# A change to a kernel

A Trainium2 kernel in raw Bass. Each change is traced through the code before it is run; then its result is given, and at the end why.

## The inputs

From the reference program:

~~~python
D_MODEL = 1024
BATCH = 1
SEQ = 512
DEPTH = 2
CTX_LEN = 256
GRID_W = 64
Q_BLOCK = 128
RET_CHUNK = 128
ROPE_BASE = 10000.0
NORM_EPS = 1e-6
N_MOD = 6
RET_HEADS = 4
RET_DK = 128
RET_DV = 256
RET_DECAY_START = 5.0
RET_BWD_OFFSET = 0.5
MLA_HEADS = 8
MLA_Q_RANK = 256
MLA_KV_RANK = 256
MLA_NOPE = 64
MLA_ROPE = 32
MLA_V = 128
GQA_HEADS = 8
GQA_KV_HEADS = 2
GQA_HD = 128
FFN_HIDDEN = ((8 * D_MODEL + 3 * 256 - 1) // (3 * 256)) * 256
RET_W = RET_HEADS * RET_DV
MLA_W = MLA_HEADS * MLA_V
GQA_W = GQA_HEADS * GQA_HD
N_BRANCH = 3
IN_SIZES = (
    RET_HEADS * RET_DK,
    RET_HEADS * RET_DK,
    RET_W,
    RET_W,
    MLA_Q_RANK,
    MLA_KV_RANK,
    MLA_ROPE,
    GQA_W,
    GQA_KV_HEADS * GQA_HD,
    GQA_KV_HEADS * GQA_HD,
    N_BRANCH * D_MODEL,
)
IN_DIM = sum(IN_SIZES)
kernel_name = 'hybrid_ret_mla_gqa_dit_trunk'
_drawn_inputs = setup_inputs
def setup_inputs(seed: int = 0) -> dict:
    key = jax.random.key(seed)
    ks = jax.random.split(key, 22)
    f32 = jnp.float32
    D = D_MODEL
    def normal(k, shape, s=1.0):
        return jax.random.normal(k, shape, f32) * s
    def dense(k, shape, fan_in, gain=1.0):
        return jax.random.normal(k, shape, f32) * (gain * fan_in ** -0.5)
    def norm_gain(k, shape):
        return 1.0 + 0.02 * jax.random.normal(k, shape, f32)
    return {
        'x': normal(ks[0], (BATCH, SEQ, D)),
        'c': normal(ks[1], (BATCH, D)),
        'ctx': normal(ks[2], (BATCH, CTX_LEN, D)),
        'c_ctx': normal(ks[3], (D,)),
        'w_mod': dense(ks[4], (DEPTH, D, N_MOD * D), D, 0.5),
        'b_mod': normal(ks[5], (DEPTH, N_MOD * D), 0.02),
        'g_mix': norm_gain(ks[6], (DEPTH, D)),
        'w_in': dense(ks[7], (DEPTH, D, IN_DIM), D),
        'g_mla_q': norm_gain(ks[8], (DEPTH, MLA_Q_RANK)),
        'g_mla_kv': norm_gain(ks[9], (DEPTH, MLA_KV_RANK)),
        'w_mla_qb': dense(ks[10], (DEPTH, MLA_Q_RANK, MLA_HEADS * (MLA_NOPE + MLA_ROPE)), MLA_Q_RANK),
        'w_mla_kvb': dense(ks[11], (DEPTH, MLA_KV_RANK, MLA_HEADS * (MLA_NOPE + MLA_V)), MLA_KV_RANK),
        'g_gqa_q': norm_gain(ks[12], (DEPTH, GQA_HD)),
        'g_gqa_k': norm_gain(ks[13], (DEPTH, GQA_HD)),
        'w_ret_o': dense(ks[14], (DEPTH, RET_W, D), RET_W),
        'w_mla_o': dense(ks[15], (DEPTH, MLA_W, D), MLA_W),
        'w_gqa_o': dense(ks[16], (DEPTH, GQA_W, D), GQA_W),
        'w_out': dense(ks[17], (DEPTH, D, D), D),
        'g_ffn': norm_gain(ks[18], (DEPTH, D)),
        'w_ffn_in': dense(ks[19], (DEPTH, D, 2 * FFN_HIDDEN), D),
        'w_ffn_out': dense(ks[20], (DEPTH, FFN_HIDDEN, D), FFN_HIDDEN),
        'g_final': norm_gain(ks[21], (D,)),
    }
def setup_inputs(seed=0):
    import zlib
    import numpy as np
    out = dict(_drawn_inputs(seed))
    spreads = {}
    factors = {'g_mix': 8.0,
     'g_mla_q': 8.0,
     'g_mla_kv': 8.0,
     'w_mla_qb': 2.944,
     'g_gqa_q': 8.0,
     'g_gqa_k': 8.0,
     'g_ffn': 6.684,
     'g_final': 2.743}
    for name, (base, spread) in spreads.items():
        noise = np.random.default_rng([zlib.crc32(name.encode()), seed]).standard_normal(out[name].shape)
        drawn = base * np.exp(spread * noise) if base else spread * noise
        out[name] = jnp.asarray(drawn.astype(out[name].dtype))
    for name, factor in factors.items():
        out[name] = (out[name] * factor).astype(out[name].dtype)
    return out
~~~

## The kernel

This version passes the check below. Parts that the changes do not touch are left out, as marked.

~~~python
from contextlib import ExitStack
import numpy as np
import concourse.bass as bass
from concourse import mybir
F32 = mybir.dt.float32
F32R = mybir.dt.float32r
ALU = mybir.AluOpType
ACT = mybir.ActivationFunctionType
AX = mybir.AxisListType
P = 128
D = 1024
LAT = 512
CTX = 256
TOK = LAT + CTX
DEPTH = 2
KT = D // P
# ... lines 17 to 19 left out
RET_HEADS, RET_DK, RET_DV = 4, 128, 256
MLA_HEADS, MLA_RANK, MLA_NOPE, MLA_ROPE, MLA_V = 8, 256, 64, 32, 128
MLA_QK = MLA_NOPE + MLA_ROPE
RKT = MLA_RANK // P
GQA_HEADS, GQA_KV, GQA_HD = 8, 2, 128
FFN = 2816
FT = FFN // P
# ... lines 27 to 35 stand in the diff
NCONST = 4
O_RQ = 0
O_RK = O_RQ + RET_HEADS * RET_DK
O_RV = O_RK + RET_HEADS * RET_DK
O_RG = O_RV + RET_HEADS * RET_DV
# ... lines 41 to 45 left out
O_GV = O_GK + GQA_KV * GQA_HD
O_GATE = O_GV + GQA_KV * GQA_HD
G_LAYER = 2 * KT + 2 * RKT + 2
G_FINAL = DEPTH * G_LAYER
NGAIN = G_FINAL + KT
DEC1 = LAT + 3 * P
DEC2 = LAT + P
DEC = DEC1 + DEC2
def add(a, b, times=1):
    out = dict(a)
    for name, n in b.items():
        out[name] = out.get(name, 0) + n * times
# ... lines 58 to 64 stand in the diff
LAG = {"s_rinv": 1, "s_pn": 1, "t_ready": 2, "t_hi": 2, "t_lo": 2, "y_ready": 2, "y_hi": 2, "y_lo": 2}
def attention(nq, first=0, last=0):
    out = {name: nq for name in ("s_ready", "s_max", "s_nm", "s_exp")}
    for name, lag in LAG.items():
        out[name] = (nq // 2 if name[0] == "y" else nq) + lag * (last - first)
# ... lines 70 to 75 left out
def plan():
    phases, now = [], {"f_lo": 2, "y_lo": 1, "m_add": 1}
    def phase(kind, layer, turns, per, once=(), **args):
        nonlocal now
        once = dict(once)
        phases.append(dict(kind=kind, layer=layer, turns=turns, per=per, base=dict(now), once=once, **args))
        now = add(add(now, once), per, turns)
    for layer in range(DEPTH):
        full = layer < DEPTH - 1
        nt = TOK if full else LAT
        nq = nt // P
        units = 8 if full else 6
# ... lines 88 to 92 left out
        phase("mods", layer, 0, {}, {"mod": 1 + layer}, gains=range(1 + layer))
        summed = {"sq_used": 1, "n_std": 1, "n_rstd": 1, "n_diag": 1, "n_bc": 1}
        if layer:
            phase("summed", layer, 0, {}, summed, nt=TOK)
        phase("norm", layer, 0, {}, norm, nt=TOK, first=True)
        phase("mla_in", layer, 0, {}, total(
            {"chunk": 6, "free0": 3, "free1": 2, "v_stat": 2, "v_std": 2, "v_rstd": 2,
# ... lines 100 to 126 stand in the diff
        phase("out", layer, KT // 2, total({"chunk": 2, "free0": 1, "free1": 1}, sums, *[VECTOR] * (2 * nmod)),
              nt=nt, kt=KT, mod=2, nmod=nmod, j0=5 * KT, home=0, sums=True)
        if layer == 0:
            phase("mods", layer, 0, {}, {"mod": 1}, gains=(1,))
        phase("summed", layer, 0, {}, summed, nt=nt)
        phase("norm", layer, 0, {}, norm, nt=nt, first=False)
        for g, (t0, n) in enumerate(GROUPS):
            phase("ffn", layer, n // 2, {"chunk": 4, "free0": 2, "free1": 2, "f_hi": 2, "f_lo": 2},
                  nt=nt, paired=g == 0)
            nmod = 2 - 2 * layer
# ... lines 137 to 148 left out
    def __init__(self, ph, i=0, end=False):
# ... lines 150 to 152 left out
    def v(self, name, k=0):
        per = self.per.get(name, 0)
        at = self.base.get(name, 0) + k
        return at + self.i * per if per else at
# ... lines 157 to 160 left out
class Tiles:
    def __init__(self, at, ka, nq, first):
        self.at, self.ka, self.nq, self.first = at, ka, nq, first
    def v(self, name, m):
        n = self.nq // 2 if name[0] == "y" else self.nq
        return self.at.v(name, self.ka * n + m + 1 + (0 if self.first else LAG.get(name, 0)))
    def steps(self, last):
# ... lines 168 to 170 left out
    def prob(self, m):
# ... lines 172 to 184 left out
def build(nc, a):
    ctx = ExitStack()
    with ctx:
# ... lines 188 to 190 left out
        def sem(name):
            if name not in sems:
                sems[name] = ctx.enter_context(nc.semaphore(name))
            return sems[name]
        at = (nc.sbuf_base + 31) // 32 * 32
# ... lines 196 to 198 left out
        at = (nc.sbuf_base + 31) // 32 * 32
        early = nc.alloc_sbuf_tensor_at("early", [P, EARLY, CH], F32, offset=at)
        hh, hl = sb("hh", [P, KT, TOK], F32R), sb("hl", [P, KT, TOK], F32R)
        at = (nc.sbuf_base + 31) // 32 * 32
        yh, yl = sb("yh", [P, KT, TOK], F32R), sb("yl", [P, KT, TOK], F32R)
        side = nc.alloc_sbuf_tensor_at("side", [P, KT, TOK], F32, offset=at)
        raw = sb("raw", [P, 2, CH])
        wh, wl = sb("wh", [P, 2, CH], F32R), sb("wl", [P, 2, CH], F32R)
        kh, kl = sb("kh", [P, TOK], F32R), sb("kl", [P, TOK], F32R)
        qh, ql = sb("qh", [P, TOK], F32R), sb("ql", [P, TOK], F32R)
        q2h, q2l = sb("q2h", [P, TOK], F32R), sb("q2l", [P, TOK], F32R)
        vh, vl = sb("vh", [P, 2, TOK], F32R), sb("vl", [P, 2, TOK], F32R)
        tmp = sb("tmp", [P, 3, TOK])
        prob = sb("prob", [P, 4, TOK])
        pth, ptl = sb("pth", [P, 6, 2 * P], F32R), sb("ptl", [P, 6, 2 * P], F32R)
        rope = sb("rope", [P, 2, LAT])
        at = (nc.sbuf_base + 31) // 32 * 32
        fence = sb("fence", [P, DEC + 8])
        dec = nc.alloc_sbuf_tensor_at("dec", [P, DEC], F32, offset=at)
# ... lines 218 to 237 left out
        def home(kind, i, k=0):
# ... lines 239 to 244 left out
        def pair(slot):
            return ps[:, 2 * BANK * slot:2 * BANK * slot + TOK]
# ... lines 247 to 252 left out
        FOLD = (6 * BANK, 7 * BANK)
        vh_f = vh[:, :, :].rearrange("p a b -> p (a b)")
# ... lines 255 to 262 stand in the diff
        @block.sync
        def _(sp):
# ... lines 265 to 277 left out
        def _(act):
            def split(at, k):
                s = at.slot(k)
                act.wait_ge(sem(f"raw_in{s}"), at.half(k) * 16)
                used = at.v("chunk", k - 1)
                if not isinstance(used, int) or used > 0:
                    act.wait_ge(sem("product"), used)
                act.activation(wh[:, s, :], raw[:, s, :], ACT.Copy).then_inc(sem("w_hi"), 1)
            def plain(at, kc, slot, dst, rows=P, nt=TOK):
                act.wait_ge(sem("product"), at.v("chunk", kc + 1))
                act.activation(dst[0:rows, 0:nt], pair(slot)[0:rows, 0:nt], ACT.Copy).then_inc(sem("e_hi"), 1)
            def std(at, k, nt, n, rows=P):
                act.wait_ge(sem("v_stat"), at.v("v_stat", k + 1))
                act.activation(tmp[0:rows, 2, 0:nt], pair(AUX)[0:rows, 0:nt], ACT.Sqrt, bias=eps[0:rows, :],
                               scale=1.0 / n).then_inc(sem("v_std"), 1)
            def roped(at, kc, kv, kf, slot, dst, rows, r0, nt, scale=1.0, before=lambda: None):
                act.wait_ge(sem("product"), at.v("chunk", kc + 1))
                act.wait_ge(sem("v_lo"), at.v("v_lo", kv))
                act.activation(tmp[0:rows, 0, 0:nt], pair(slot)[0:rows, 0:nt], ACT.Copy,
                               scale=scale).then_inc(sem(f"free{slot}"), 1)
                before()
                act.wait_ge(sem("v_full"), at.v("v_full", kf + 1))
                act.activation(dst[r0:rows, 0:nt], tmp[r0:rows, 0, 0:nt], ACT.Copy).then_inc(sem("v_hi"), 1)
# ... lines 301 to 305 left out
            def attend(at, ka, nt, scale, home, fill=lambda n: None, first=False, last=False):
                c = Tiles(at, ka, nt // P, first)
                for n in range(c.steps(last)):
                    if n < c.nq:
# ... lines 310 to 315 left out
                        act.activation(prob[:, c.prob(n), 0:w], ps[:, s0:s0 + w], ACT.Exp, bias=nm[:, n:n + 1],
                                       scale=scale(n), accum_out=rs[:, n:n + 1]).then_inc(sem("s_exp"), 1)
# ... lines 318 to 321 left out
                    if c.has(m):
                        st = c.span(m)
                        act.wait_ge(sem("t_ready"), c.v("t_ready", m))
                        act.activation(pth[:, 0:st, (m % 2) * P:(m % 2) * P + P],
                                       ps[:, TRANS:TRANS + st * P].rearrange("p (s q) -> p s q", q=P),
                                       ACT.Copy).then_inc(sem("t_hi"), 1)
            def y_hi(c, b, home):
                col = 2 * P * (b % (c.nq // 2))
# ... lines 330 to 348 stand in the diff
                q, pieces, k, v = mla_steps(nt // P, raws)
                ck = c0 + 1 + raws
                def fill(n):
                    if query and n == q:
                        split(at, c0 + 1)
                        act.wait_ge(sem("product"), at.v("chunk", c0 + 1))
                        act.wait_ge(sem("v_lo"), at.v("v_lo", kp))
                        act.activation(tmp[:, 0, 0:nt], pair(0)[:, 0:nt], ACT.Copy).then_inc(sem("free0"), 1)
                    for j, steps in enumerate(pieces):
# ... lines 358 to 364 stand in the diff
                    if query and n == k:
                        act.wait_ge(sem("k_ready"), at.v("k_ready", kp + 1))
                        act.activation(keys[par][0][0:MLA_NOPE, :], pair(0)[0:MLA_NOPE, :], ACT.Copy).then_inc(
# ... lines 368 to 373 left out
            def gqa_query(at, c0, f0, kq, kg, par, nt, layer, raws=GQA_RAWS, query=True):
                col = layer * G_LAYER + 2 * KT + 2 * RKT
                qs, pieces = gqa_steps(nt // P, raws)
                def fill(n):
# ... lines 378 to 382 left out
                    if query and n == qs[-1]:
                        act.wait_ge(sem("product"), at.v("chunk", c0 + 1))
                        act.wait_ge(sem("v_lo"), at.v("v_lo", kq))
                        act.activation(tmp[:, 0, 0:nt], pair(0)[:, 0:nt], ACT.Copy, scale=gains[:, col:col + 1])
                        act.activation(tmp[:, 2, 0:nt], pair(0)[:, 0:nt], ACT.Square).then_inc(sem("free0"), 1)
                    if query and n == 2:
                        act.wait_ge(sem("v_stat"), at.v("v_stat", kq + 1))
                        act.activation(qsc[:, par, 0:nt // P], ps[:, QSUM:QSUM + nt // P], ACT.Sqrt,
                                       bias=eps[:, :], scale=1.0 / GQA_HD).then_inc(sem("v_std"), 1)
                    if query and n == 3:
                        act.wait_ge(sem("v_full"), at.v("v_full", kq + 1))
                        act.activation(queries[par][0][:, 0:nt], tmp[:, 0, 0:nt], ACT.Copy).then_inc(
# ... lines 395 to 401 stand in the diff
                    sem("m_in"), 16)
            def mod_row(at, km):
                act.wait_ge(sem("m_prod"), at.v("m_prod", km + 1))
                act.activation(tmp[:, 2, (km % 2) * P:(km % 2 + 1) * P], ps[:, ROW:ROW + P],
                               ACT.Copy).then_inc(sem("m_row"), 1)
            def root(at, n, dst, src):
                if at.v("chunk") < NCHUNK:
# ... lines 409 to 429 left out
            for ph in PHASES:
# ... lines 431 to 466 left out
                            act.wait_ge(sem("product"), at.v("chunk", 2 * j + k + 1))
                            if j:
                                act.wait_ge(sem("v_lo"), at.v("v_lo", 2))
# ... lines 470 to 478 left out
                                           ACT.Copy).then_inc(sem("v_hi"), 1)
# ... lines 480 to 483 left out
                        sem("v_hi"), 1)
                elif kind in ("mla_first", "gqa_first"):
                    head, scale = heads(ph)
# ... lines 487 to 491 left out
                elif kind in ("mla", "gqa"):
                    head, scale = heads(ph)
# ... lines 494 to 500 left out
                elif kind in ("mla_last", "gqa_last"):
                    head, scale = heads(ph)
                    attend(at, 0, nt, scale(1), home(kind, MLA_HEADS // 2 - 1, 1),
                           head(at, 0, 0, 0, 0, 0, query=False), last=True)
                elif kind == "gqa_in":
                    act.wait_ge(sem("free1"), at.v("free1"))
                    act.dma_start(rope[:, :, :], a["rope"][0]).then_inc(sem("tab_in"), 16)
                    for j in range(GQA_KV):
                        split(at, 2 * j + 1)
                        act.wait_ge(sem("product"), at.v("chunk", 2 * j + 1))
                        act.wait_ge(sem("v_lo"), at.v("v_lo", j))
                        act.activation(tmp[:, 0, :], pair(0)[:, :], ACT.Copy)
                        act.activation(tmp[:, 1, :], pair(0)[:, :], ACT.Square).then_inc(sem("free0"), 1)
                        split(at, 2 * j + 2)
                        act.wait_ge(sem("product"), at.v("chunk", 2 * j + 2))
                        act.activation(prob[:, 0, :], pair(1)[:, :], ACT.Copy).then_inc(sem("free1"), 1)
                        std(at, j, TOK, GQA_HD)
                        act.wait_ge(sem("vt"), at.v("vt", j + 1))
                        act.activation(vh[:, j, :], pair(1)[:, :], ACT.Copy).then_inc(sem("vt_hi"), 1)
                        act.wait_ge(sem("v_full"), at.v("v_full", j + 1))
# ... lines 521 to 527 stand in the diff
                            if ph["nmod"]:
                                mod_load(2 * i + (ph["j0"] + k))
                            split(t, k + 1)
                            act.wait_ge(sem("g_in"), t.v("g_in", k + 1) * 16)
# ... lines 532 to 538 stand in the diff
                    act.wait_ge(sem("v_lo"), at.v("v_lo"))
                    load_gate(at, 0, ph["g0"])
                    with act.Fori(0, turns - 1) as i:
                        turn(i)
                    turn(turns - 1, last=True)
                elif kind == "ret":
                    act.wait_ge(sem("free1"), at.v("free1"))
                    split(at, 1)
                    def turn(i, last=False):
                        t = At(ph, i)
                        act.dma_start(dec[:, :], a["dec"][bass.ds(i, 1)].rearrange("a p n -> (a p) n")).then_inc(
# ... lines 550 to 576 stand in the diff
                            act.wait_ge(sem("rs_sd"), t.v("rs_sd", u + 1))
                            if u >= 3:
                                act.wait_ge(sem("rs_used"), t.v("rs_used", u - 2))
                            act.activation(pth_f[:, (u % 3) * LAT:(u % 3) * LAT + w], prob[:, u % 3, 0:w],
                                           ACT.Copy).then_inc(sem("rs_hi"), 1)
                        act.wait_ge(sem("rs_used"), t.v("rs_used", units))
                        for e in range(2):
# ... lines 584 to 590 stand in the diff
                        for e in range(2):
                            act.wait_ge(sem("v_full"), t.v("v_full", 3 + e))
                            act.activation(yh[:, bass.ds(2 * i + e, 1), 0:nt], prob[:, e, 0:nt],
                                           ACT.Copy).then_inc(sem("v_hi"), 1)
# ... lines 595 to 598 left out
                    act.wait_ge(sem("mg_add"), at.v("mg_add"))
# ... lines 600 to 633 left out
                            act.wait_ge(sem("product"), t.v("chunk", 2 * k + 1))
                            act.wait_ge(sem("free1"), t.v("free1", k - 1))
                            act.activation(tmp[:, k, 0:nt], pair(0)[:, 0:nt], ACT.Silu).then_inc(sem("free0"), 1)
                            split(t, 2 * k + 2)
                            act.wait_ge(sem("free1"), t.v("free1", k + 1))
# ... lines 639 to 650 left out
        def _(dve):
            def split(at, k):
                s = at.slot(k)
                dve.wait_ge(sem("w_hi"), at.v("chunk", k + 1))
                dve.tensor_tensor(wl[:, s, :], raw[:, s, :], wh[:, s, :].bitcast(F32), ALU.subtract).then_inc(
                    sem("w_lo"), 1)
# ... lines 657 to 664 left out
            def roped(at, kv, kp, slot, kfree, hi, lo, r0, nt):
                dve.wait_ge(sem(f"free{slot}"), at.v(f"free{slot}", kfree))
                cosine(at, r0)
                sine(at, kp, r0)
                dve.wait_ge(sem("v_full"), at.v("v_full", kv[1] + 1))
                dve.wait_ge(sem("v_hi"), at.v("v_hi", kv[0] + 1))
                dve.tensor_tensor(lo[r0:P, 0:nt], tmp[r0:P, 0, 0:nt], hi[r0:P, 0:nt].bitcast(F32),
                                  ALU.subtract).then_inc(sem("v_lo"), 1)
# ... lines 673 to 718 left out
                                  ALU.add).then_inc(sem("v_full"), 1)
            def query_lo(at, kv, par, nt):
                dve.wait_ge(sem("v_full"), at.v("v_full", kv + 1))
                dve.wait_ge(sem("v_hi"), at.v("v_hi", kv + 1))
                dve.tensor_tensor(queries[par][1][:, 0:nt], tmp[:, 0, 0:nt],
                                  queries[par][0][:, 0:nt].bitcast(F32), ALU.subtract).then_inc(
                    sem("v_lo"), 1)
# ... lines 726 to 731 left out
                        dve.wait_ge(sem("free0"), at.v("free0", f0 + 1))
# ... lines 733 to 756 left out
                        dve.wait_ge(sem("free0"), at.v("free0", f0 + 1))
# ... lines 758 to 778 left out
                                  ALU.add).then_inc(sem("m_add"), 1)
# ... lines 780 to 786 left out
            for ph in PHASES:
# ... lines 788 to 794 left out
                                      ALU.add).then_inc(sem("m_add"), 1)
                elif kind == "mods":
                    dve.wait_ge(sem("m_add"), at.v("m_add"))
# ... lines 798 to 854 left out
                            dve.wait_ge(sem("v_hi"), at.v("v_hi", 2 * j + k + 1))
                            dve.tensor_tensor(ranks[:, j, 1, k, 0:nt_j], tmp[:, k, 0:nt_j],
                                              ranks[:, j, 0, k, 0:nt_j].bitcast(F32), ALU.subtract).then_inc(
                                sem("v_lo"), 1)
# ... lines 859 to 864 left out
                    dve.wait_ge(sem("v_hi"), at.v("v_hi", 6))
                    dve.tensor_tensor(k2l[rows, :], tmp[rows, 0, :], k2h[rows, :].bitcast(F32),
                                      ALU.subtract).then_inc(sem("v_lo"), 1)
                elif kind in ("mla_first", "gqa_first"):
                    head, scale = heads(ph)
# ... lines 870 to 874 left out
                elif kind in ("mla", "gqa"):
                    head, scale = heads(ph)
# ... lines 877 to 883 left out
                elif kind in ("mla_last", "gqa_last"):
                    head, scale = heads(ph)
                    attend(at, 0, nt, scale(1), home(kind, MLA_HEADS // 2 - 1, 1),
                           head(at, 0, 0, 0, 0, 0, query=False), last=True)
                elif kind == "gqa_in":
                    tabs += 1
                    dve.wait_ge(sem("tab_in"), 16 * tabs)
                    for j in range(GQA_KV):
# ... lines 892 to 894 left out
                        col = g0 + 2 * KT + 2 * RKT + 1
# ... lines 896 to 903 left out
                elif kind == "merge":
                    with dve.Fori(0, turns) as i:
                        t = At(ph, i)
                        for k in range(2):
                            split(t, k + 1)
                            dve.wait_ge(sem("g_sig"), t.v("g_sig", k + 1))
                            dve.wait_ge(sem("product"), t.v("chunk", k + 1))
                            z = xz[:, bass.ds(2 * i + k, 1), 0:nt]
                            dve.tensor_tensor(z if ph["first"] else prob[:, k:k + 1, 0:nt],
                                              pair(k)[:, 0:nt].unsqueeze(1), tmp[:, k:k + 1, 0:nt],
                                              ALU.mult).then_inc(sem(f"free{k}"), 1)
                            if not ph["first"]:
                                dve.wait_ge(sem(f"free{k}"), t.v(f"free{k}", 1))
                                dve.tensor_tensor(z, z, prob[:, k:k + 1, 0:nt], ALU.add).then_inc(sem("mg_add"), 1)
                                dve.wait_ge(sem("mg_add"), t.v("mg_add", k + 1))
                            if ph["nmod"]:
                                mod_add(t, k, 0, 2 * i + (ph["j0"] + k))
                elif kind == "ret":
# ... lines 922 to 937 stand in the diff
                            w = LAT if u < 6 else CTX
                            d0 = (3 * P - P * u if u < 4 else DEC1 + P - P * (u - 4) if u < 6
                                  else 3 * P - P * (u - 6))
                            dve.wait_ge(sem("rs_ready"), t.v("rs_ready", u + 1))
                            if u >= 3:
                                dve.wait_ge(sem("rs_lo"), t.v("rs_lo", u - 2))
# ... lines 944 to 950 stand in the diff
                                              ALU.mult).then_inc(sem(f"free{e}"), 1)
                        dve.wait_ge(sem("v_std"), t.v("v_std", 1))
# ... lines 953 to 959 stand in the diff
                            dve.wait_ge(sem("v_full"), t.v("v_full", 3 + e))
                            dve.wait_ge(sem("v_hi"), t.v("v_hi", 3 + e))
                            dve.tensor_tensor(yl[:, bass.ds(2 * i + e, 1), 0:nt], prob[:, e:e + 1, 0:nt],
                                              yh[:, bass.ds(2 * i + e, 1), 0:nt].bitcast(F32),
                                              ALU.subtract).then_inc(sem("v_lo"), 1)
# ... lines 965 to 974 left out
                    dve.wait_ge(sem("m_add"), at.v("m_add"))
# ... lines 976 to 986 left out
                            dve.wait_ge(sem("product"), t.v("chunk", k + 1))
# ... lines 988 to 1011 left out
                            dve.wait_ge(sem("free0"), t.v("free0", k + 1))
                            dve.wait_ge(sem("product"), t.v("chunk", 2 * k + 2))
                            dve.wait_ge(sem("f_lo"), t.v("f_lo", k - 1))
                            dve.tensor_tensor(prob[:, k, 0:nt], pair(1)[:, 0:nt], tmp[:, k, 0:nt],
                                              ALU.mult).then_inc(sem("free1"), 1)
# ... lines 1017 to 1042 left out
            pool.memset(mark[:, 3:4], 0.0).then_inc(sem("m_add"), 1)
# ... lines 1044 to 1047 left out
                    pool.wait_ge(sem("product"), at.v("chunk"))
# ... lines 1049 to 1085 left out
        def _(pe):
# ... lines 1087 to 1091 left out
            def project(at, kc, slot, kfree, mov, kts, nt, cut, rows=P, kt0=0, ktn=None, done=True, piece=False, late={}):
                s = at.slot(kc)
                if kfree is not None and (at.base.get(f"free{slot}", 0) + kfree > 0 or not isinstance(at.i, int)):
                    pe.wait_ge(sem(f"free{slot}"), at.v(f"free{slot}", kfree))
                pe.wait_ge(sem("w_lo"), at.v("chunk", kc + 1))
                for kt in range(kts):
                    g = kt0 + kt
                    if g in late:
                        pe.wait_ge(sem(late[g][0]), late[g][1])
                    outs = [(pair(slot)[0:rows, r0:r1], (r0, r1)) for r0, r1 in ranges(nt)]
                    ins = three(outs, [w[:, s, cut(kt if piece else g)] for w in (wh, wl)],
                                [lambda c, x=x: x(g, c) for x in mov], g == 0, g == (ktn or kts) - 1)
                if done:
                    ins.then_inc(sem("product"), 1)
                return ins
# ... lines 1107 to 1119 left out
                            ins.then_inc(sem("product"), 1)
# ... lines 1121 to 1184 left out
                pe.wait_ge(sem("m_add"), at.v("m_add", km - 1))
                pe.matmul(ps[:, FOLD[km % 2]:FOLD[km % 2] + 2], tmp[:, 2, (km % 2) * P:(km % 2 + 1) * P],
                          sel[:, :], start=True, stop=True).then_inc(sem("m_fold"), 1)
            def gate(at, kc, f, steps, n, nt):
                if n in steps:
                    j, w = steps.index(n), KT // len(steps)
                    project(at, kc, 0, None if j else f, H, w, nt, whole, kt0=j * w, ktn=KT,
                            done=j == len(steps) - 1)
            def mla_head(at, c0, f0, kp, nt, raws=MLA_RAWS, query=True):
                q, pieces, k, v = mla_steps(nt // P, raws)
                ck, fk = c0 + 1 + raws, f0 + 1 + raws
                s = at.slot(ck)
                def fill(n):
# ... lines 1198 to 1204 stand in the diff
                        for kt in range(RKT):
                            ins = three([(pair(0)[0:MLA_NOPE, r0:r1], (r0, r1)) for r0, r1 in ranges(TOK)],
# ... lines 1207 to 1209 left out
                    if query and n == v:
                        pe.wait_ge(sem("free0"), at.v("free0", fk + 1))
# ... lines 1212 to 1217 left out
                        ins.then_inc(sem("product"), 1)
# ... lines 1219 to 1225 left out
                        pe.wait_ge(sem("free0"), at.v("free0", f0 + 1))
# ... lines 1227 to 1240 left out
            for ph in PHASES:
# ... lines 1242 to 1287 left out
                    pe.wait_ge(sem("v_lo"), at.v("v_lo"))
# ... lines 1289 to 1291 left out
                    pe.wait_ge(sem("v_lo"), at.v("v_lo", 1))
# ... lines 1293 to 1300 left out
                            pe.wait_ge(sem("v_lo"), t.v("v_lo", k))
# ... lines 1302 to 1304 left out
                    pe.wait_ge(sem("v_lo"), at.v("v_lo"))
                    attend(at, 0, 1, nt, heads(ph)(at, 0, 0, 0, query=False), last=True)
                elif kind == "gqa_in":
                    pe.wait_ge(sem("m_add"), at.v("m_add"))
# ... lines 1309 to 1313 left out
                        pe.wait_ge(sem("free0"), at.v("free0", j + 1))
                        stats(at, tmp, (1,), TOK, j)
                        pe.wait_ge(sem("free1"), at.v("free1", j + 1))
# ... lines 1317 to 1320 left out
                elif kind == "merge":
                    with pe.Fori(0, turns) as i:
                        t = At(ph, i)
                        for k in range(2):
                            if k == 0:
                                pe.wait_ge(sem("v_lo"), at.v("v_lo"))
                                pe.wait_ge(sem("y_lo"), at.v("y_lo"))
                            for r in range(2):
                                project(t, k, k, None if r else 0, Y, KT // 2, nt, whole, kt0=r * KT // 2, ktn=KT,
                                        done=r == 1)
                                if ph["nmod"]:
                                    (mod_fold if r else mod_row)(t, k)
                elif kind == "ret":
# ... lines 1334 to 1356 stand in the diff
                            if u >= 3:
                                pe.wait_ge(sem("rs_sd"), t.v("rs_sd", u - 2))
                            tile = u if u < 6 else u - 2
                            r0, r1 = span(u)
                            three([(ps[:, (4 + u % 3) * BANK:(4 + u % 3) * BANK + r1 - r0], (r0, r1))],
                                  [x[:, tile * P:(tile + 1) * P] for x in (kh, kl)],
                                  [lambda c, x=x: x[:, c[0]:c[1]] for x in (qh, ql)], True, True).then_inc(
                                sem("rs_ready"), 1)
# ... lines 1365 to 1378 left out
                        pe.wait_ge(sem("y_sq"), t.v("y_sq", 2))
# ... lines 1380 to 1441 left out
def stream_of(w):
    out = np.zeros((NCHUNK, P, CH), np.float32)
    n = 0
    def put(m, at=0, step=P):
        nonlocal n
        kt, cols = m.shape[0] // P, m.shape[1]
        out[n].reshape(P, CH // step, step)[:, :kt, at:at + cols] = m.reshape(kt, P, cols).transpose(1, 0, 2)
        n += 1
# ... lines 1450 to 1456 left out
    for layer in range(DEPTH):
        win = w["w_in"][layer]
        col = lambda o, k=0, c=P: win[:, o + k * P:o + k * P + c]
        for o in (O_CQ, O_CKV):
            for k in range(RKT):
                put(col(o, k))
# ... lines 1463 to 1495 stand in the diff
                put(col(O_RG, 2 * h + e))
        merge("w_ret_o")
        for m in range(KT):
            put(w["w_out"][layer][:, m * P:(m + 1) * P])
# ... lines 1500 to 1536 left out
~~~

## The check

Each version is built for the chip and then run in the instruction-level simulator with its race detector on. The run must end, and the outputs must be finite and agree with the reference within bounds. A version can fail by a data race, a semaphore race, a deadlock, NaN or inf, wrong values, a read of memory that it has not written, or a refusal by the build. The simulator fills memory that was never written with NaN and refuses most reads of bytes that still belong to an earlier tile. The race detector takes semaphore waits and drains, with what follows from them, as order. Queue order serves between TensorE's matmuls and transposes, except in the row-tile case below; on another engine it does not order a compute instruction's write after an earlier compute instruction's read, whatever the distance. It also counts as data races, when nothing orders them, two engines on one PSUM bank and 32-partition quadrant, reads included; two matmuls from different row tiles of one tiling mode into one bank and quadrant; and two Pool instructions in which different Q7 cores both read or both write the same 16 partitions, the cores being counted from each operand's start partition. A wait on an engine's compute instruction covers its earlier compute instructions. Most reads of SBUF or PSUM bytes last written under another tensor's name are refused, padding included.

## Change 1, to the kernel above

~~~diff
--- before.py
+++ after.py
@@ -27,9 +27,8 @@
 GROUPS = [(0, 8), (8, 8), (16, 6)]
 N_MOD = 6
 EARLY = 2 * KT
-NGATE = 3 * KT
-GATE_ORDER = (1, 2, 0)
-MLA_RAWS, GQA_RAWS = 2, 1
+NRAW = 4 * KT
+MLA_RAWS, GQA_RAWS = 2, 2
 CH = KT * P
 STRIP = 32
 NSTRIP = P // STRIP
@@ -58,7 +57,7 @@
     return out
 PLAIN = {"e_hi": 1}
 VECTOR = {"m_in": 1, "m_prod": 1, "m_row": 1, "m_fold": 1, "m_add": 1}
-GATED = {"chunk": 1, "free0": 1, "g_out": 1}
+SPILLED = {"chunk": 1, "free0": 1, "g_out": 1}
 VALUES = {"vt": 1, "vt_hi": 1, "vt_lo": 1}
 ROPED = {"v_c": 1, "v_s": 2, "v_full": 1, "v_hi": 1, "v_lo": 1}
 NORMED = {"v_stat": 1, "v_std": 1, "v_rstd": 1, "v_norm": 1}
@@ -100,27 +99,27 @@
              "v_norm": 4, "v_hi": 5, "v_lo": 5, "tab": 1}, ROPED))
         head = total({"chunk": 2, "free0": 3, "k_ready": 1}, PLAIN, PLAIN, ROPED)
         att = attention(nq)
-        raws = [GATED] * MLA_RAWS
+        raws = [SPILLED] * MLA_RAWS
         phase("mla_first", layer, 0, {}, total(head, head, *raws, attention(nq, first=1)), nt=nt)
         phase("mla", layer, MLA_HEADS // 2 - 1, total(head, head, att, att, *raws, *raws), nt=nt)
         phase("mla_last", layer, 0, {}, total(*raws, attention(nq, last=1)), nt=nt)
         nmod = 1 - layer
         merge = total({"chunk": 2, "free0": 1, "free1": 1, "mg_add": 2, "g_in": 2, "g_sig": 2}, *[VECTOR] * (2 * nmod))
         phase("merge", layer, KT // 2, add(merge, {"mg_add": -2}), nt=nt, first=True, nmod=nmod, j0=2 * KT,
-              g0=NGATE * layer)
+              g0=NRAW * layer, gs=2)
         phase("gqa_in", layer, 0, {}, total(
             {"tab": 1}, *[total({"chunk": 2, "free0": 1, "free1": 1}, VALUES, ROPED, NORMED)] * GQA_KV))
         query = total({"chunk": 1, "free0": 1}, NORMED, ROPED)
-        raws = [GATED] * GQA_RAWS
+        raws = [SPILLED] * GQA_RAWS
         phase("gqa_first", layer, 0, {}, total(query, query, *raws, attention(nq, first=1)), nt=nt)
         phase("gqa", layer, GQA_HEADS // 2 - 1, total(query, query, att, att, *raws, *raws), nt=nt)
         phase("gqa_last", layer, 0, {}, total(*raws, attention(nq, last=1)), nt=nt)
-        phase("merge", layer, KT // 2, merge, nt=nt, first=False, nmod=nmod, j0=3 * KT, g0=NGATE * layer + KT)
+        phase("merge", layer, KT // 2, merge, nt=nt, first=False, nmod=nmod, j0=3 * KT, g0=NRAW * layer + 2 * KT, gs=1)
         phase("ret", layer, RET_HEADS, total(
-            {"chunk": 6, "free0": 4, "free1": 4, "dec": 1, "rs_ready": units, "rs_sd": units,
+            {"chunk": 4, "free0": 3, "free1": 3, "dec": 1, "g_in": 2, "rs_ready": units, "rs_sd": units,
              "rs_hi": units, "rs_lo": units, "rs_used": units, "v_stat": 1, "v_std": 1, "v_rstd": 1,
-             "y_sq": 2, "v_full": 2, "v_hi": 2, "v_lo": 2}, ROPED, ROPED, VALUES), nt=nt)
-        phase("merge", layer, KT // 2, merge, nt=nt, first=False, nmod=nmod, j0=4 * KT, g0=NGATE * layer + 2 * KT)
+             "y_sq": 2, "v_full": 2, "v_hi": 2, "v_lo": 2}, ROPED, ROPED, VALUES), nt=nt, g0=NRAW * layer + 1)
+        phase("merge", layer, KT // 2, merge, nt=nt, first=False, nmod=nmod, j0=4 * KT, g0=NRAW * layer + 3 * KT, gs=1)
         phase("z", layer, 0, {}, {"z_hi": KT, "z_lo": KT}, nt=nt)
         phase("zero", layer, 0, {}, {"o_acc": 2})
         sums = {"o_sq": 2, "o_acc": 2}
@@ -255,8 +254,8 @@
         vl_f = vl[:, :, :].rearrange("p a b -> p (a b)")
         pth_f = pth[:, :, :].rearrange("p a b -> p (a b)")
         ptl_f = ptl[:, :, :].rearrange("p a b -> p (a b)")
-        gspill = nc.dram_tensor("gspill", (DEPTH * NGATE, P, TOK), F32, kind="Internal").ap()
-        def gate_row(j):
+        gspill = nc.dram_tensor("gspill", (DEPTH * NRAW, P, TOK), F32, kind="Internal").ap()
+        def spilled(j):
             return gspill[bass.ds(j, 1)].rearrange("a p n -> (a p) n")
         xspill = nc.dram_tensor("xspill", (D, TOK), F32, kind="Internal").ap()
         block = ctx.enter_context(nc.Block())
@@ -330,19 +329,19 @@
                 act.wait_ge(sem("y_ready"), c.v("y_ready", b))
                 act.activation(yh[:, bass.ds(home(b), 1), col:col + 2 * P], ps[:, OUTS:OUTS + 2 * P],
                                ACT.Copy).then_inc(sem("y_hi"), 1)
-            def gate_out(at, kc, f, kg, nt):
+            def spill(at, kc, f, kg, nt, full):
                 act.wait_ge(sem("product"), at.v("chunk", kc + 1))
                 out = at.v("g_out", kg)
                 if not isinstance(out, int) or out > 0:
                     act.wait_ge(sem("g_out"), out * 16)
-                if nt > LAT:
-                    stage, row = prob[:, 3, 0:nt], gate_row(out)
-                    act.activation(stage, pair(0)[:, 0:nt], ACT.Copy).then_inc(sem("free0"), 1)
+                if full:
+                    stage, row, value = prob[:, 3, 0:nt], spilled(out), pair(0)[:, 0:nt]
                 else:
-                    stage = side[:, 0:2, LAT:TOK]
-                    row = gate_row(out)[:, 0:LAT].rearrange("p (a n) -> p a n", a=2)
-                    act.activation(stage, pair(0)[:, 0:nt].rearrange("p (a n) -> p a n", a=2), ACT.Copy).then_inc(
-                        sem("free0"), 1)
+                    a = nt // (TOK - LAT)
+                    stage = side[:, 0:a, LAT:TOK]
+                    row = spilled(out)[:, 0:nt].rearrange("p (a n) -> p a n", a=a)
+                    value = pair(0)[:, 0:nt].rearrange("p (a n) -> p a n", a=a)
+                act.activation(stage, value, ACT.Copy).then_inc(sem("free0"), 1)
                 act.wait_ge(sem("free0"), at.v("free0", f + 1))
                 act.dma_start(row, stage).then_inc(sem("g_out"), 16)
             def mla_head(at, c0, f0, kp, kg, par, nt, raws=MLA_RAWS, query=True):
@@ -358,7 +357,7 @@
                         if n == steps[0]:
                             split(at, c0 + query + j + 1)
                         if n == steps[-1]:
-                            gate_out(at, c0 + query + j, f0 + query + j, kg + j, nt)
+                            spill(at, c0 + query + j, f0 + query + j, kg + j, (nt, TOK)[j], nt > LAT)
                     if query and n == q + 2:
                         act.wait_ge(sem("v_full"), at.v("v_full", kp + 1))
                         act.activation(queries[par][0][:, 0:nt], tmp[:, 0, 0:nt], ACT.Copy).then_inc(sem("v_hi"), 1)
@@ -395,7 +394,7 @@
                             sem("v_hi"), 1)
                     for j, steps in enumerate(pieces):
                         if n == steps[-1]:
-                            gate_out(at, c0 + query + j, f0 + query + j, kg + j, nt)
+                            spill(at, c0 + query + j, f0 + query + j, kg + j, nt, nt > LAT)
                 return fill
             def mod_load(j):
                 act.dma_start(mraw[:, :], a["wmod"][bass.ds(j, 1)].rearrange("a p n -> (a p) n")).then_inc(
@@ -521,7 +520,7 @@
                         act.activation(keys[j][0][:, :], tmp[:, 0, :], ACT.Copy).then_inc(sem("v_hi"), 1)
                 elif kind == "merge":
                     def load_gate(t, k, j):
-                        act.dma_start(tmp[:, k, 0:nt], gate_row(j)[:, 0:nt]).then_inc(sem("g_in"), 16)
+                        act.dma_start(tmp[:, k, 0:nt], spilled(j)[:, 0:nt]).then_inc(sem("g_in"), 16)
                     def turn(i, last=False):
                         t = At(ph, i)
                         for k in range(2):
@@ -532,7 +531,7 @@
                             act.activation(tmp[:, k, 0:nt], tmp[:, k, 0:nt], ACT.Sigmoid).then_inc(sem("g_sig"), 1)
                             if not (last and k):
                                 act.wait_ge(sem(f"free{1 - k}"), t.v(f"free{1 - k}", k))
-                                load_gate(t, 1 - k, 2 * i + (ph["g0"] + k + 1))
+                                load_gate(t, 1 - k, 2 * ph["gs"] * i + (ph["g0"] + ph["gs"] * (k + 1)))
                             if ph["nmod"]:
                                 mod_row(t, k)
                     act.wait_ge(sem("g_out"), at.v("g_out") * 16)
@@ -550,27 +549,23 @@
                             sem("dec_in"), 16)
                         act.wait_ge(sem("v_lo"), t.v("v_lo"))
                         for e in range(2):
-                            if e:
-                                split(t, 2)
-                            act.wait_ge(sem("product"), t.v("chunk", e + 1))
-                            act.activation(prob[:, e, :], pair(e)[:, :], ACT.Copy).then_inc(sem(f"free{e}"), 1)
-                        split(t, 3)
-                        act.wait_ge(sem("product"), t.v("chunk", 3))
+                            act.dma_start(prob[:, e, :], spilled(4 * i + (ph["g0"] + 2 * e))).then_inc(sem("g_in"), 16)
+                        act.wait_ge(sem("product"), t.v("chunk", 1))
                         act.activation(tmp[:, 0, 0:nt], pair(0)[:, 0:nt], ACT.Copy).then_inc(sem("free0"), 1)
+                        split(t, 2)
                         act.wait_ge(sem("vt"), t.v("vt", 1))
                         act.activation(vh_f[:, :], ps[:, 5 * BANK:8 * BANK], ACT.Copy).then_inc(sem("vt_hi"), 1)
-                        split(t, 4)
                         act.wait_ge(sem("v_full"), t.v("v_full", 1))
                         act.activation(qh[:, 0:nt], tmp[:, 0, 0:nt], ACT.Copy).then_inc(sem("v_hi"), 1)
-                        roped(t, 3, 1, 1, 1, kh, P, 0, TOK, scale=RET_DK ** -0.5, before=lambda: split(t, 5))
+                        roped(t, 1, 1, 1, 1, kh, P, 0, TOK, scale=RET_DK ** -0.5, before=lambda: split(t, 3))
                         for e in range(2):
-                            act.wait_ge(sem("product"), t.v("chunk", 5 + e))
+                            act.wait_ge(sem("product"), t.v("chunk", 3 + e))
                             if e == 0:
                                 act.wait_ge(sem("v_lo"), t.v("v_lo", 2))
                             act.activation(tmp[:, 1 + e, 0:nt], pair(e)[:, 0:nt], ACT.Silu).then_inc(
                                 sem(f"free{e}"), 1)
                             if e == 0:
-                                split(t, 6)
+                                split(t, 4)
                         units = 8 if nt > LAT else 6
                         for u in range(units):
                             w = LAT if u < 6 else CTX
@@ -584,7 +579,7 @@
                             act.activation((tmp[:, 0, 0:nt], prob[:, 2, 0:nt])[e], pair(e)[:, 0:nt],
                                            ACT.Square).then_inc(sem("y_sq"), 1)
                         if not last:
-                            split(t, 7)
+                            split(t, 5)
                         act.wait_ge(sem("v_stat"), t.v("v_stat", 1))
                         act.activation(prob[:, 2, 0:nt], pair(AUX)[:, 0:nt], ACT.Sqrt, bias=eps[:, :],
                                        scale=1.0 / RET_DV).then_inc(sem("v_std"), 1)
@@ -922,16 +917,14 @@
                     split(at, 1)
                     def turn(i, last=False):
                         t = At(ph, i)
-                        for k in range(2, 4):
-                            split(t, k)
+                        split(t, 2)
                         dve.wait_ge(sem("vt_hi"), t.v("vt_hi", 1))
                         dve.tensor_tensor(vl_f[:, :], ps[:, 5 * BANK:8 * BANK], vh_f[:, :].bitcast(F32),
                                           ALU.subtract).then_inc(sem("vt_lo"), 1)
+                        roped(t, (0, 0), 0, 0, 1, qh, ql, 0, nt)
+                        split(t, 3)
+                        roped(t, (1, 1), 1, 1, 1, kh, kl, 0, TOK)
                         split(t, 4)
-                        roped(t, (0, 0), 0, 0, 2, qh, ql, 0, nt)
-                        split(t, 5)
-                        roped(t, (1, 1), 1, 1, 2, kh, kl, 0, TOK)
-                        split(t, 6)
                         units = 8 if nt > LAT else 6
                         dve.wait_ge(sem("dec_in"), t.v("dec", 1) * 16)
                         for u in range(units):
@@ -944,7 +937,7 @@
                             dve.tensor_tensor(prob[:, u % 3, 0:w], ps[:, (4 + u % 3) * BANK:(4 + u % 3) * BANK + w],
                                               dec[:, d0:d0 + w], ALU.mult).then_inc(sem("rs_sd"), 1)
                         if not last:
-                            split(t, 7)
+                            split(t, 5)
                         for e in range(2):
                             dve.wait_ge(sem("y_sq"), t.v("y_sq", e + 1))
                             dve.tensor_tensor(prob[:, e, 0:nt], pair(e)[:, 0:nt], tmp[:, 1 + e, 0:nt],
@@ -953,7 +946,7 @@
                         dve.reciprocal(prob[:, 2, 0:nt], prob[:, 2, 0:nt]).then_inc(sem("v_rstd"), 1)
                         dve.wait_ge(sem("v_rstd"), t.v("v_rstd", 1))
                         for e in range(2):
-                            dve.wait_ge(sem(f"free{e}"), t.v(f"free{e}", 4))
+                            dve.wait_ge(sem(f"free{e}"), t.v(f"free{e}", 3))
                             dve.tensor_tensor(prob[:, e, 0:nt], prob[:, e, 0:nt], prob[:, 2, 0:nt],
                                               ALU.mult).then_inc(sem("v_full"), 1)
                         for e in range(2):
@@ -1198,7 +1191,7 @@
                     if query and n == q:
                         project(at, c0, 0, f0, R[0], RKT, nt, whole)
                     for j, steps in enumerate(pieces):
-                        gate(at, c0 + query + j, f0 + query + j, steps, n, nt)
+                        gate(at, c0 + query + j, f0 + query + j, steps, n, (nt, TOK)[j])
                     if query and n == k:
                         pe.wait_ge(sem("free0"), at.v("free0", fk))
                         pe.wait_ge(sem("w_lo"), at.v("chunk", ck + 1))
@@ -1334,23 +1327,21 @@
                     units = 8 if nt > LAT else 6
                     with pe.Fori(0, turns) as i:
                         t = At(ph, i)
-                        for e in range(2):
-                            project(t, e, e, 0, H, KT, TOK, whole)
-                        project(t, 2, 0, 1, H, KT, nt, whole)
+                        project(t, 0, 0, 0, H, KT, nt, whole)
                         pe.wait_ge(sem("v_std"), t.v("v_std"))
                         pe.wait_ge(sem("v_lo"), t.v("v_lo"))
-                        pe.wait_ge(sem("free1"), t.v("free1", 1))
+                        pe.wait_ge(sem("g_in"), t.v("g_in", 2) * 16)
                         for tt in range(TOK // P):
                             for e in range(2):
                                 c0 = 5 * BANK + (2 * tt + e) * P
                                 ins = pe.transpose(ps[:, c0:c0 + P], prob[:, e, tt * P:(tt + 1) * P], ident[:, :])
                         ins.then_inc(sem("vt"), 1)
-                        project(t, 3, 1, 1, H, KT, TOK, whole)
-                        project(t, 4, 0, 2, H, KT, nt, whole)
-                        project(t, 5, 1, 2, H, KT, nt, whole)
+                        project(t, 1, 1, 0, H, KT, TOK, whole)
+                        for e in range(2):
+                            project(t, 2 + e, e, 1, H, KT, nt, whole)
                         pe.wait_ge(sem("v_lo"), t.v("v_lo", 2))
                         for e in range(2):
-                            pe.wait_ge(sem(f"free{e}"), t.v(f"free{e}", 3))
+                            pe.wait_ge(sem(f"free{e}"), t.v(f"free{e}", 2))
                         def span(u):
                             return (0, LAT) if u < 6 else (LAT, TOK)
                         def score(u):
@@ -1463,33 +1454,35 @@
         kr = split_rope(np.pad(col(O_KR, 0, MLA_ROPE), ((0, 0), (MLA_NOPE, 0))), MLA_NOPE)
         for k in range(2):
             put(kr[k * D // 2:(k + 1) * D // 2])
-        def gate(j):
-            put(col(O_GATE + GATE_ORDER[j // KT] * D, j % KT))
+        def gate(branch, m):
+            put(col(O_GATE + branch * D, m))
+        def latent_raws(j):
+            gate(1, j)
+            put(col(O_RV, j))
+        def grouped_raws(j):
+            for r in (2 * j, 2 * j + 1):
+                gate((2, 0)[r // KT], r % KT)
         def merge(name):
             for m in range(KT):
                 put(w[name][layer][:, m * P:(m + 1) * P])
         for h in range(MLA_HEADS):
             step = MLA_NOPE + MLA_V
             put(split_rope(w["w_mla_qb"][layer][:, h * MLA_QK:(h + 1) * MLA_QK], MLA_NOPE))
-            for j in range(MLA_RAWS if h else 0):
-                gate(MLA_RAWS * (h - 1) + j)
+            if h:
+                latent_raws(h - 1)
             put(w["w_mla_kvb"][layer][:, h * step:(h + 1) * step], step=256)
-        for j in range(MLA_RAWS):
-            gate(MLA_RAWS * (MLA_HEADS - 1) + j)
+        latent_raws(MLA_HEADS - 1)
         merge("w_mla_o")
         for kv in range(GQA_KV):
             put(split_rope(col(O_GK, kv), 0))
             put(col(O_GV, kv))
         for h in range(GQA_HEADS):
             put(split_rope(col(O_GQ, h % GQA_KV * (GQA_HEADS // GQA_KV) + h // GQA_KV), 0))
-            for j in range(GQA_RAWS if h else 0):
-                gate(MLA_RAWS * MLA_HEADS + GQA_RAWS * (h - 1) + j)
-        for j in range(GQA_RAWS):
-            gate(MLA_RAWS * MLA_HEADS + GQA_RAWS * (GQA_HEADS - 1) + j)
+            if h:
+                grouped_raws(h - 1)
+        grouped_raws(GQA_HEADS - 1)
         merge("w_gqa_o")
         for h in range(RET_HEADS):
-            for e in range(2):
-                put(col(O_RV, 2 * h + e))
             put(split_rope(col(O_RQ, h), 0))
             put(split_rope(col(O_RK, h), 0))
             for e in range(2):
~~~

### Trace

1. The hunks, in order.
 - Constants: `NRAW = 4 * KT` (32) replaces `NGATE` (24), and GQA_RAWS goes from 1 to 2.
 - `GATED` is renamed `SPILLED`.
 - Plan: `g0` and `gs` on the merges, a `ret` count of chunk 4, free0/free1 3 and g_in 2.
 - DRAM `gspill` grows to 64 rows.
 - `gate_out` becomes `spill`, with stage `prob[:, 3]` or `side[:, 0:a, LAT:TOK]`.
 - ACT callers pass a width per piece.
 - Merge loads: the row stride becomes `gs`.
 - ACT `ret`: two DMAs into `prob[:, e, :]` replace two projections and copies; the splits are renumbered.
 - DVE `ret`: splits and free counts are renumbered.
 - PE: the second MLA piece has width TOK; PE `ret` waits `g_in` before the transposes.
 - Stream: V columns move into the MLA heads, and gate 2 into GQA.

2. Stream against spill rows. `latent_raws(j)` puts gate 1 column j, then V column j, so MLA spills go to rows 2j and 2j+1 of the layer. GQA rows 16..23 hold gate 2 and 24..31 gate 0. Merge one starts at 32·layer and loads `2 * gs * i + g0 + gs * (k + 1)`: i=0 gives rows 2 and 4, and i=3 k=0 gives row 14. Merge two starts at row 16 and merge three at row 24, step 1. `ret` reads 4i + 1 + 2e: head 0 rows 1 and 3, head 3 rows 13 and 15, which are V columns 2i+e. Each layer makes 16 + 16 spills, so `g_out` as a row index reaches 32 and then 64. All agree.

3. Chunk total. Each layer loses 4·2 in `ret` and gains 8 in GQA, so the stream length is unchanged. `ret` goes from 6 to 4 per turn, and the `gqa` loop from 4 to 6; both are even, so slots keep their parity over a turn. The printed GQA callers take `raws` as a parameter; the body of `gqa_steps` is left out.

4. Does layer 1 write all the V columns that `ret` reads? There nt=512, and piece 1 has width `(nt, TOK)[1]` = 768. So `a` = 3, stage `side[:, 0:3, 512:768]`, row `[:, 0:768]`. The stage lies over yh rows 0 to 2 in columns 512..767, and layer 1's y uses `0:nt` = 512. The projection reads H over TOK, which `norm` filled with nt=TOK. The DMA waits for the staging copy through `free0`, and a new stage waits `g_out`. The gate rows hold 512 columns and merges read `0:nt`. Closed.

5. Counts in `ret`. Chunk 1 goes to pair 0 (free0 1), chunk 2 to pair 1 (free1 1 in `roped`), chunks 3 and 4 to pairs 0 and 1 (free 2), and the `ALU.mult` makes 3. DVE `roped` waits 1 and 1, PE waits 2 before scoring, and DVE waits 3 before normalising. ACT's split 2 follows the product of chunk 1, split 3 sits in `before()` after the product of chunk 2, split 4 follows Silu 0, and split 5 prepares the next turn. DVE splits in the same order, and nothing PE needs for chunk n lies behind chunk n. No cycle shows.

6. `g_in` in `ret`: two DMAs of 16 each, and PE waits `t.v("g_in", 2) * 16`, the full sum, so partial completions cannot meet it. The next turn's DMAs follow `v_lo` of this turn, which comes after the transposes. The earlier merge's loads were all waited for on ACT before sigmoid. Closed.

7. Do the spill rows land before `ret` reads them? ACT waits `sem("g_out")` at the full count at each merge start, and no spill follows the GQA merge's wait before `ret`. Closed.

8. Who touched `prob[:, 0]` and `prob[:, 1]` before the new DMA? For turn 1 onward, `act.wait_ge(sem("v_lo"), t.v("v_lo"))` names the last subtraction of the previous turn on DVE, which covers DVE's earlier reads of `prob`; ACT's own copy into yh is covered through `v_hi`, which that subtraction awaited.

9. Turn 0 follows the GQA merge, with `first=False`. For k=1 of its last turn DVE runs the multiply into `prob[:, 1:2, 0:nt]` with `.then_inc(sem("free1"), 1)`, waits `free1`, then `tensor_tensor(z, z, prob[:, k:k + 1, 0:nt], ALU.add).then_inc(sem("mg_add"), 1)`. The add reads `prob[:, 1]` after the `free1` increment.

10. What has ACT waited for by then? At `ret` start it waits `free1` at `at.v("free1")`, met by that multiply. `split(at, 1)` waits `raw_in` of `ret`'s second chunk, whose load does not wait for the add, and `product` of the merge's last chunk, which precedes the multiply. The dec DMA adds no wait. `v_lo` at turn 0 is the phase's base count, and a merge increments no `v_lo`. Then `act.dma_start(prob[:, e, :], ...)` is issued. Nothing here names `mg_add`; ACT's wait on it stands later, before z.

11. Does another chain cover the add? In the removed code the writer of `prob[:, e]` waited for `product` of a `ret` chunk; that product needs PE's wait on `w_lo`, and DVE's split for it comes after the add. The new DMAs stand before `act.wait_ge(sem("product"), t.v("chunk", 1))`, so that chain no longer reaches them. In layer 0 the modulation steps lie between, but layer 1 has nmod = 0 and not even those. The dispatch lines at the head of ACT's phase loop are left out; the printed lines give no such wait.

12. For e=0 the case differs: the add for k=0 precedes the k=1 multiply on DVE, so `free1` covers it. Only `prob[:, 1, 0:nt]` is open. The Trainium skill's DMA page says engines run independently and the completion semaphore is the author's ordering, so DMA latency orders nothing.

13. The finding: the DMA for e=1 in `ret` turn 0 writes bytes that the merge's last add may still read, unordered in both layers. Values, counts and rows otherwise agree, so a write-after-read data race reported by the detector is the expected first failure.

Verdict before the run: it fails with a data race (chance of passing: 8 in 100).

### Result

The version failed with a data race.

~~~text
RaceCondition: Single-core race (core 0)
WRITE(prob) without proper synchronization with prior op READ(prob) which is DVE instruction #736, but this WRITE is only synchronized with DVE instructions through #735. The current op is SDMA packets on HWDGE queue of Activation (qActDynamicHW) engines 0,1,2,3,4,5,6,7,8,9,10,11,12,13,14,15 (#73 on engine 0).
Prior Instruction I-5241 : DVE TensorTensor out=[dt.float32@xz_49_set:R[DVE_tmp_5246][[6144, 128], [1, 768]]] in=[dt.float32@xz_49_set:R[DVE_tmp_5246][[6144, 128], [1, 768]], dt.float32@prob_set+768:[[3072, 128], [1, 768]]] op=AluOpType.add  update:S[mg_add]++1
Current Instruction I-1383 : ACT DMACopy out=[dt.float32@prob_set+768:[[3072, 128], [1, 768]], R64[Activation_bcreg0_lo:Activation_bcreg0_hi]] in=[dt.float32@gspill_set:R[Activation_tmp_1381][[768, 128], [1, 768]], R64[Activation_bcreg0_lo:Activation_bcreg0_hi]] queue=qActDynamicHW mode=Copy oob_is_err=True cce_op=AluOpType.bypass single_packet=False ant_dge_precooked=True  update:S[g_in]+=16
~~~

## Trying a fix

Steps 9 to 13 found it. Prior I-5241, DVE #736, is the `mg_add` add reading `prob_set+768`; current I-1383 is the e=1 DMA, synchronized only through #735. ACT's `ret` entry must wait for the full `mg_add` base, once, before both loads.

~~~diff
--- before.py
+++ after.py
@@ -543,4 +543,5 @@
                 elif kind == "ret":
                     act.wait_ge(sem("free1"), at.v("free1"))
+                    act.wait_ge(sem("mg_add"), at.v("mg_add"))
                     split(at, 1)
                     def turn(i, last=False):
~~~

The wait covers the last GQA merge add in both layers; later turns are already ordered by `v_lo`. DVE makes that add without needing anything from ACT's `ret` phase, so no cycle arises, and the next `mg_add` increments come only in the following merge. The width, 768 columns, places the race in layer 0, so layer 1's three-row `side` staging and the left-out `gqa_steps` with two pieces remain the risk. Chance of passing: 85 in 100.

The patched version failed with a data race.

~~~text
PsumBankConflict: PSUM bank conflict (core 0): PE WRITE(ps) and the earlier DVE READ(ps) both use PSUM bank 7, partitions 0-31, and nothing orders them: the earlier instruction is DVE instruction #737 and engine PE is only synchronized with DVE instructions through #736. Two engines may not access one 2048-byte PSUM bank within the same 32-partition quadrant at the same time, reads included and whether or not their bytes overlap (here partitions 0-127 on DVE and 0-127 on PE): the bank is one single-ported RAM per partition and the hardware does not arbitrate. On trn2 the NEFF runs to completion and NRT reports TRAINIUM_NC_ERROR_TYPE_PSUM_COLLISION (NRT_EXEC_COMPLETED_WITH_ERR, code 1004), a colliding read can return corrupted data and a colliding Activation or DVE write is mostly dropped; measured for every pairing of a PE write, an Activation read or write and a DVE read or write in one block, clean across quadrants and across banks. Order the two with a semaphore wait, or put them on different banks. (neuron-cc's scheduler fences such pairs, in a pass concourse does not run; Tile s
~~~

### A second try, on top of the first

The first fault is gone: PE now fails as synchronized through DVE #736, the `mg_add` add. A second fault shows. DVE #737 reads bank 7 next; likely it is `mod_add`'s read of `FOLD[1]`, written by `mod_fold`, in layer 0's last merge turn. PE's first transposes write `5 * BANK` to `8 * BANK`. The merge's last `split(t, 2)` already supplies `w_lo` for `ret`'s chunk 0, before `mod_add`. The removed chunk-1 projection before the transposes needed DVE's `split(at, 1)`, issued after `mod_add`; now only chunk 0 precedes them, and `g_in`, `v_std`, `v_lo` do not cover #737. PE must wait for the base `m_add` before the transposes; the chunk-0 projection uses pair 0 and may run earlier. The message is cut after "Tile s".

~~~diff
--- before.py
+++ after.py
@@ -1333,4 +1333,5 @@
                         pe.wait_ge(sem("v_lo"), t.v("v_lo"))
                         pe.wait_ge(sem("g_in"), t.v("g_in", 2) * 16)
+                        pe.wait_ge(sem("m_add"), at.v("m_add"))
                         for tt in range(TOK // P):
                             for e in range(2):
~~~

The base `m_add` includes both modulation adds of every earlier merge turn, so the wait covers #737 and the bank 6 read before it. `ret` adds no `m_add`, so the wait holds at once in later turns, and DVE's adds need only folds PE has already issued. Left over are layer 1, whose `side` staging and two-piece GQA have perhaps not run, and any left-out access that the removed projections also ordered. Chance of passing: 78 in 100.

The patched version passed the check.

The run confirms both waits together; the `m_add` wait had no run alone, nor was the patched version run on a chip. They cure both races. "before both loads" is more than needed: by step 12 only the e=1 DMA has to wait for the add. Reading #737 as `mod_add` rests on its left-out body.

## Why change 1 failed

The check's rule decides the first race: a wait on an engine's compute instruction covers that instruction and its earlier compute instructions, so `free1` cannot stand for the add behind it. Before the change, ACT's copy into `prob[:, 1, :]` waited for `product` of `ret`'s second chunk, whose DVE split is queued behind the add. The first chunk would not have served: its DVE split is the merge's last `split(t, 2)`, before the add.

The second race, which the trace missed, falls under the check's bank rule: two engines on one PSUM bank and 32-partition quadrant need order, reads included. The Trainium skill's PSUM page says that the hardware does not arbitrate such a pair. Before the change, PE's own wait on `w_lo` for that second chunk stood before the transposes and ordered them after DVE's modulation read. Step 3's totals and step 6's `g_in` sum stayed right, because neither concerns this order.

The Trainium skill's architecture page calls unsynchronised access to one memory a real hazard.

On a chip. The dec DMA issued first likely delays the write past the add; not run on a chip.

The trace in hindsight. The forecast of a data race was right, by the right cause, decided in steps 9 to 11. Step 12's narrowing to e=1 holds, but it misattributes "engines run independently": the DMA page speaks of SDMA engines finishing independently, while the compute engines' independence is on the architecture page.

Step 11 is too broad where it puts the DVE split for the chunk behind each removed copy after the add: that holds for `ret`'s second chunk, while the first chunk's split comes before the last add. It also rested partly on left-out dispatch lines; the result settles that they supply no order. The reported race is in layer 0, where the modulation steps give none either.

Step 13 says that "Values, counts and rows otherwise agree", and the pass of the patched version bears that out. It did not ask what else the removed projections ordered. Step 11 followed their chain for ACT's writes to `prob` and did not follow it for PE's transposes into banks 5 to 7, where the second race lay. Steps 2 to 5 hold.

To carry over. When a DMA replaces a copy that waited for a product, list the readers of the destination in the phase before, and check that a remaining wait, directly or through a chain, covers the last reader: where that reader is a compute instruction, its own increment or that of a later compute instruction on its engine serves, and that of the instruction before it does not. Do the same for each later access that stood behind the removed projections, and for a PSUM bank count every other engine's access to it, reads included.
